# A change to a kernel

A Trainium2 kernel in raw Bass. Each change is traced through the code before it is run; then its result is given, and at the end why.

## The inputs

From the reference program:

~~~python
D_MODEL = 1024
BATCH = 1
SEQ = 512
DEPTH = 1
N_HEADS = 8
N_KV = 2
GQ = N_HEADS // N_KV
HD = 64
Q_WIDTH = N_HEADS * HD
KV_WIDTH = N_KV * HD
WINDOW = 128
BLK = 128
N_FGROUPS = 4
FG_DIM = 128
F_WIDTH = N_FGROUPS * FG_DIM
N_BUCKETS = 32
MAX_DIST = 128
D_FF = 2816
EPS = 1e-6
NEG = -1e30
IN_WIDTH = Q_WIDTH + 2 * KV_WIDTH + F_WIDTH + 2 * D_MODEL
kernel_name = "hybrid_window_gqa_fnet_gated_macaron"
_drawn_inputs = setup_inputs
def setup_inputs(seed: int = 0) -> dict:
    key = jax.random.key(seed)
    ks = jax.random.split(key, 20)
    f32 = jnp.float32
    def w(k, shape, fan_in):
        return jax.random.normal(k, shape, f32) * (fan_in ** -0.5)
    def gain(k, shape):
        return 1.0 + 0.02 * jax.random.normal(k, shape, f32)
    return {
        "x": jax.random.normal(ks[0], (BATCH, SEQ, D_MODEL), f32),
        "g_ffn1": gain(ks[1], (DEPTH, D_MODEL)),
        "w_up1": w(ks[2], (DEPTH, D_MODEL, 2 * D_FF), D_MODEL),
        "w_down1": w(ks[3], (DEPTH, D_FF, D_MODEL), D_FF),
        "g_mix": gain(ks[4], (DEPTH, D_MODEL)),
        "w_in": w(ks[5], (DEPTH, D_MODEL, IN_WIDTH), D_MODEL),
        "b_gate": 0.01 * jax.random.normal(ks[6], (DEPTH, 2 * D_MODEL), f32),
        "sink": 0.5 * jax.random.normal(ks[7], (DEPTH, N_HEADS), f32),
        "rel_bias": 0.5 * jax.random.normal(ks[8], (N_BUCKETS, N_HEADS), f32),
        "w_branch_a": w(ks[9], (DEPTH, Q_WIDTH, D_MODEL), Q_WIDTH),
        "w_branch_b": w(ks[10], (DEPTH, F_WIDTH, D_MODEL), F_WIDTH),
        "w_out": w(ks[11], (DEPTH, D_MODEL, D_MODEL), D_MODEL),
        "g_ffn2": gain(ks[12], (DEPTH, D_MODEL)),
        "w_up2": w(ks[13], (DEPTH, D_MODEL, 2 * D_FF), D_MODEL),
        "w_down2": w(ks[14], (DEPTH, D_FF, D_MODEL), D_FF),
        "g_final": gain(ks[15], (D_MODEL,)),
    }
def setup_inputs(seed=0):
    import zlib
    import numpy as np
    out = dict(_drawn_inputs(seed))
    spreads = {}
    factors = {'g_ffn1': 6.11,
     'g_mix': 7.208,
     'b_gate': 64.0,
     'sink': 8.0,
     'g_ffn2': 7.717,
     'g_final': 8.168}
    for name, (base, spread) in spreads.items():
        noise = np.random.default_rng([zlib.crc32(name.encode()), seed]).standard_normal(out[name].shape)
        drawn = base * np.exp(spread * noise) if base else spread * noise
        out[name] = __import__('jax').numpy.asarray(drawn.astype(out[name].dtype))
    for name, factor in factors.items():
        out[name] = (out[name] * factor).astype(out[name].dtype)
    return out
~~~

## The kernel

This version passes the check below. Parts that the changes do not touch are left out, as marked.

~~~python
from contextlib import ExitStack
import numpy as np
import concourse.bass as bass
from concourse import mybir
F32 = mybir.dt.float32
F32R = mybir.dt.float32r
ACT = mybir.ActivationFunctionType
ALU = mybir.AluOpType
P = 128
SEQ, D_MODEL, D_FF = 512, 1024, 2816
N_HEADS, N_KV, HD = 8, 2, 64
GQ = N_HEADS // N_KV
BLK = WINDOW = 128
N_BUCKETS, MAX_DIST = 32, 128
N_FGROUPS, FG_DIM = 4, 128
Q_WIDTH, KV_WIDTH, F_WIDTH = N_HEADS * HD, N_KV * HD, N_FGROUPS * FG_DIM
EPS, NEG = 1e-6, -1e30
DK = D_MODEL // P
FK = D_FF // P
TB = SEQ // P
# ... lines 21 to 51 left out
NORM_FFN1, NORM_MIX, NORM_FFN2, NORM_FINAL = range(4)
# ... lines 53 to 64 left out
CONV = [7, 8, 9, 1, 2, 3, 4, 5, 6, 0, 10]
NHALF = SEQ // 2
TP = TB // 2
CH_AT = 2 * TP * NHALF
# ... lines 69 to 78 stand in the diff
    rel = np.arange(-WINDOW, WINDOW + 1)
    half = N_BUCKETS // 2
    max_exact = half // 2
    n = np.abs(rel)
# ... lines 83 to 87 left out
def shape_constants():
# ... lines 89 to 98 left out
    onehot = np.zeros((N_BUCKETS, NREL + 1), np.float32)
# ... lines 100 to 169 left out
def build(nc, io):
# ... lines 171 to 177 left out
    bias_rows = nc.dram_tensor("bias_rows", [N_HEADS, SEQ], F32, kind="Internal").ap()
    with ExitStack() as ctx:
# ... lines 180 to 182 left out
        def place(name, shape, dt, offset=None):
            here = at[0] if offset is None else offset
            size = int(np.prod(shape[1:])) * 4
            t = nc.alloc_sbuf_tensor_at(name, shape, dt, offset=here)
            if offset is None:
                at[0] = here + (size + 31) // 32 * 32
            return t, here, (size + 31) // 32 * 32
        cos_t, _, _ = place("cos_t", [P, NHALF + 2], F32)
        consts, _, _ = place("consts", [P, ROWS], F32)
        warm, _, _ = place("warm", [P, 2], F32)
# ... lines 193 to 198 stand in the diff
        sdiff, _, _ = place("sdiff", [P, 2, GQ], F32)
        psumr, _, _ = place("psumr", [P, 2, GQ], F32)
        esink, _, _ = place("esink", [P, 2, GQ], F32)
        den, _, _ = place("den", [P, 2, GQ], F32)
        rden, _, _ = place("rden", [P, 2, GQ], F32)
        at[0] = (at[0] + TILE_AT - 1) // TILE_AT * TILE_AT
        xT, _, _ = place("xT", [P, DK * SEQ], F32)
        h_hi, h_at, _ = place("h_hi", [P, DK * SEQ], F32R)
        h_lo, _, _ = place("h_lo", [P, DK * SEQ], F32R)
        t_sum, _, _ = place("t_sum", [P, 8, HK, HALF], F32, h_at)
        t_lo, _, _ = place("t_lo", [P, 7, HK, HALF], F32R, h_at)
        raw, _, _ = place("raw", [P, SLOTS, DK, P], F32)
        w_hi, _, _ = place("w_hi", [P, SLOTS, DK, P], F32R)
        w_lo, _, _ = place("w_lo", [P, SLOTS, DK, P], F32R)
        rstd, _, _ = place("rstd", [P, SEQ], F32)
        ssum, ssum_at, _ = place("ssum", [P, SEQ], F32)
        sq, _, _ = place("sq", [P, 2, SEQ], F32)
        p1_t, _, p1_size = place("p1_t", [P, 2, HALF], F32, ssum_at)
        u2_t, _, u2_size = place("u2_t", [P, 2, HALF], F32, ssum_at + p1_size)
        u3_t, _, _ = place("u3_t", [P, HALF], F32, ssum_at + p1_size + u2_size)
        ga_t, _, _ = place("ga_t", [P, SEQ], F32)
        gb_t, _, _ = place("gb_t", [P, SEQ], F32)
        ua_t, ua_at, _ = place("ua_t", [P, SEQ], F32)
        ub_t, _, _ = place("ub_t", [P, SEQ], F32)
        bias_row, br_at, _ = place("bias_row", [N_HEADS, SEQ], F32)
        assert br_at + SEQ * 4 == ua_at + 3 * SEQ * 4
        gate_t, up_t = [ga_t, gb_t], [ua_t, ub_t]
        s_a, _, _ = place("s_a", [P, GQ, 3 * BLK], F32, ssum_at)
        s_b, _, _ = place("s_b", [P, GQ, 3 * BLK], F32, ua_at)
        s_t = [s_a, s_b]
        uv_t, _, _ = place("uv_t", [P, 3, SEQ], F32, ssum_at)
        y_t, _, _ = place("y_t", [P, SEQ], F32)
        rows = y_t
        ident, _, _ = place("ident", [P, P], F32)
        ones, _, _ = place("ones", [P, P], F32)
        assert at[0] % (TILE_AT // 2) == 0
        a_hi, act_at, a_size = place("a_hi", [P, FK * SEQ], F32R)
        a_lo, al_at, _ = place("a_lo", [P, FK * SEQ], F32R)
        a_t, _, _ = place("a_t", [P, FK * SEQ], F32, al_at)
        hf_at = al_at + (FK - 2 * DK) * SEQ * 4
        assert FK - 2 * DK >= DIRECT
        hf_hi, _, _ = place("hf_hi", [P, DK * SEQ], F32R, hf_at)
        hf_lo, _, _ = place("hf_lo", [P, DK * SEQ], F32R, hf_at + DK * SEQ * 4)
        t_hi, _, t_size = place("t_hi", [P, 7, HK, HALF], F32R, act_at)
        raw_b, _, raw_size = place("raw_b", [P, SLOTS, DK, P], F32, act_at + t_size)
# ... lines 244 to 247 left out
        x_rows, _, xr_size = place("x_rows", [P, TB, D_MODEL], F32, act_at)
        gain_rows, gr_at, gr_size = place("gain_rows", [DK, P], F32, h_at)
        table_b, tb_at, tb_size = place("table_b", [N_BUCKETS, N_HEADS], F32, gr_at + gr_size)
        onehot, _, _ = place("onehot", [N_BUCKETS, NREL + 1], F32, tb_at + tb_size)
# ... lines 252 to 257 left out
        kp_hi, _ = reuse("kp_hi", [P, N_KV, SEQ], F32R)
        kp_lo, _ = reuse("kp_lo", [P, N_KV, SEQ], F32R)
        v_st, _ = reuse("v_st", [P, N_KV, TB, P], F32R)
# ... lines 261 to 263 left out
        qo_hi, _ = reuse("qo_hi", [P, GQ, SEQ], F32R)
        qo_lo, _ = reuse("qo_lo", [P, GQ, SEQ], F32R)
        fy_hi, _ = reuse("fy_hi", [P, N_FGROUPS, SEQ], F32R)
        fy_lo, _ = reuse("fy_lo", [P, N_FGROUPS, SEQ], F32R)
        tab_at = here[0]
        tab_hi, _ = reuse("tab_hi", [P, TABLE], F32R)
        tab_lo, _ = reuse("tab_lo", [P, TABLE], F32R)
        uv_lo, _ = reuse("uv_lo", [P, 2 * TP, SEQ], F32R)
        tab_raw, _, _ = place("tab_raw", [P, TABLE], F32, bias_at)
        pt_hi, pt_at, pt_size = place("pt_hi", [P, 2, GQ * BLK], F32R, uv_at)
        pt_lo, _, _ = place("pt_lo", [P, 2, GQ * BLK], F32R, uv_at + pt_size)
        mix_b, _, _ = place("mix_b", [P, DK * SEQ], F32, tab_at)
        m_hi, _, m_size = place("m_hi", [P, DK * SEQ], F32R, act_at)
        m_lo, _, _ = place("m_lo", [P, DK * SEQ], F32R, act_at + m_size)
        y_rows, _, _ = place("y_rows", [P, TB, D_MODEL], F32, h_at)
        banks = [ctx.enter_context(nc.psum_tensor(f"bank{i}", [P, SEQ], F32)) for i in range(8)]
        def sem(name):
            return ctx.enter_context(nc.semaphore(name))
        x_landed = [sem(f"x_landed{i}") for i in range(4)]
        gain_landed = sem("gain_landed")
        rows_landed, buckets_landed, sink_landed = sem("rows_landed"), sem("buckets_landed"), sem("sink_landed")
# ... lines 285 to 289 left out
        ident_ready, fills_ready = sem("ident_ready"), sem("fills_ready")
        sum_added, rinv_ready = sem("sum_added"), sem("rinv_ready")
        w_hi_ready, h_hi_ready, sq_ready = sem("w_hi_ready"), sem("h_hi_ready"), sem("sq_ready")
        silu_ready, a_hi_ready, gate_ready = sem("silu_ready"), sem("a_hi_ready"), sem("gate_ready")
        proj_hi_ready, tab_hi_ready, exp_ready = sem("proj_hi_ready"), sem("tab_hi_ready"), sem("exp_ready")
        o_shifted, o_added = sem("o_shifted"), sem("o_added")
# ... lines 296 to 301 stand in the diff
        gain_ready, consts_ready, row_ready = sem("gain_ready"), sem("consts_ready"), sem("row_ready")
        var_ready, diag_ready, rstd_ready = sem("var_ready"), sem("diag_ready"), sem("rstd_ready")
        proj_lo_ready, v_lo_ready, tab_lo_ready = sem("proj_lo_ready"), sem("v_lo_ready"), sem("tab_lo_ready")
# ... lines 305 to 311 left out
        w_used, turned, bias_done = sem("w_used"), sem("turned"), sem("bias_done")
        gain_turned, consts_turned = sem("gain_turned"), sem("consts_turned")
        sum_done, rstd_done, v_turned = sem("sum_done"), sem("rstd_done"), sem("v_turned")
# ... lines 315 to 325 left out
        def tile(t, m):
            if isinstance(m, int):
                return t[:, m * SEQ:(m + 1) * SEQ]
            return t[:, bass.ds(m * SEQ, SEQ)]
# ... lines 330 to 353 left out
        def _(sp):
            def load(g, dst, src, it=0, n=0):
                if g >= SLOTS or n:
                    sp.wait_ge(w_lo_ready, g - SLOTS + 1 + n * it)
                sp.dma_start(dst, src).then_inc(raw_landed[g % SLOTS], 16)
            def up(r, it, j, n=0):
                g = G_UP[r] + j
                col = it * (2 * P) + (j // 2) * P + (j % 2) * D_FF
                cols = slice(col, col + P) if isinstance(it, int) else bass.ds(sp.snap(col), P)
                load(g, raw[:, g % SLOTS, :, :], w_up[r][:, :, cols], it, n)
            def window_loads(r, q, it=0):
                if q == 1:
                    sp.wait_ge(w_lo_ready, G_WIN[r])
                elif q:
                    sp.wait_ge(w_lo_ready, G_WIN[r] + window_count(q - 2, G1) + 1 + 2 * SLOTS * it)
# ... lines 369 to 373 left out
            def down(r, m, j, n=0):
# ... lines 375 to 379 left out
                else:
                    k0, k1 = DOWN_TILES[j][0], DOWN_TILES[j][2]
                    load(g, raw[:, g % SLOTS, 2:4, :], w_down[r][:, k1:k1 + 2, cols], m, n)
                    cols = slice(m * P, (m + 1) * P) if isinstance(m, int) else bass.ds(sp.snap(m * P), P)
                    sp.dma_start(raw[:, g % SLOTS, 0:2, :], w_down[r][:, k0:k0 + 2, cols]).then_inc(down_second, 16)
            xv = x[0].rearrange("(t p) d -> p t d", p=P)
            for c in range(4):
                w = D_MODEL // 4
                sp.dma_start(x_rows[:, :, c * w:(c + 1) * w], xv[:, :, c * w:(c + 1) * w]).then_inc(x_landed[c], 16)
                if c == 0:
                    up(0, 0, 0)
            for r in range(2):
# ... lines 392 to 404 stand in the diff
                        up(r, it, j, SLOTS)
                if r == 1:
                    sp.wait_ge(w_used, G_UP[1])
                window_loads(r, 0)
                window_loads(r, 1)
                with sp.Fori(0, PAIRS // 2 - 1) as it:
                    window_loads(r, 2, it)
                    window_loads(r, 3, it)
                sp.wait_ge(s4_ready, PAIRS * (r + 1))
                for j in range(SLOTS):
                    down(r, 0, j)
                with sp.Fori(1, DK) as m:
# ... lines 417 to 427 left out
                for c in range(GQ):
                    g = G_Q + c
                    load(g, raw[:, g % SLOTS, :, 0:HD], q_cols[:, :, 0, c, :])
                    sp.dma_start(raw[:, g % SLOTS, :, HD:P], q_cols[:, :, 1, c, :]).then_inc(q_second[c], 16)
# ... lines 432 to 441 left out
                with sp.Fori(0, DK // 2) as pair:
                    for i in range(2):
# ... lines 444 to 449 left out
                        sp.dma_start(raw[0:HD, g % SLOTS, 0:GQ, :], wa_v[0, :, :, cols]).then_inc(a_second[i], 16)
# ... lines 451 to 454 left out
            for h in range(2):
                for c in range(2):
                    cols = slice(c * D_MODEL // 2, (c + 1) * D_MODEL // 2)
                    sp.wait_ge(scaled_dve, 2 * h + c + 1)
                    sp.dma_start(ov[:, 2 * h, cols], y_rows[:, 2 * h, cols]).then_inc(out_stored, 16)
            sp.wait_ge(out_stored, 16 * 2 * TB)
        @block.scalar
        def _(act):
            def copy(dst, src, scale=1.0):
                return nc.scalar.activation(dst, src, ACT.Copy, scale=scale)
            def split_hi(g, it=0, n=0):
# ... lines 466 to 478 left out
                    act.wait_ge(a_second[at_a % SLOTS // 2], 16 * turn_ + 16)
                if g >= SLOTS:
                    act.wait_ge(w_used, g - SLOTS + 1 + n * it)
# ... lines 482 to 488 stand in the diff
                else:
                    copy(gate_t[odd][:, :], tile(xT, m), scale=gain(n, m)).then_inc(h_hi_ready, 1)
                square(tile(xT, m), odd, first)
# ... lines 492 to 507 stand in the diff
                elif piece[0] == "s":
                    x_square(piece[1])
                elif piece[0] == "w":
                    split_hi(piece[1])
            def direct_hi(r, j):
                split_hi(G_UP[r] + j)
            def silu(r, d):
# ... lines 515 to 523 stand in the diff
                    act.wait_ge(row_ready, 1)
                    act.dma_start(bias_rows, bias_row[:, :]).then_inc(bias_stored, 16)
                t_rounded(r, T_B11)
                direct_hi(r, 8)
                t_rounded(r, T_1)
                t_rounded(r, T_B21)
                direct_hi(r, 9)
                t_rounded(r, T_2)
                silu(r, 2)
                t_rounded(r, T_4)
                direct_hi(r, 10)
                t_rounded(r, T_3)
                t_rounded(r, T_B22)
                silu(r, 3)
                direct_hi(r, 11)
# ... lines 539 to 623 left out
            def turned_rows(m, odd):
                act.wait_ge(y_turned, m + 1)
                dst = y_rows[:, :, m * P:(m + 1) * P] if isinstance(m, int) else y_rows[:, :, bass.ds(m * P, P)]
                copy(dst, banks[6 + odd][:, :].rearrange("p (t d) -> p t d", t=TB)).then_inc(y_rows_ready, 1)
            def ffn_down(r, it, first=False, last=False, n=2 * SLOTS):
                for j in range(2):
# ... lines 630 to 638 left out
                    nrm = NORM_MIX if r == 0 else NORM_FINAL
# ... lines 640 to 644 left out
            for r in range(2):
# ... lines 646 to 651 left out
                if r == 0:
                    act.wait_ge(consts_ready, 1)
# ... lines 654 to 659 left out
                act.dma_start(tab_raw[:, :], io["tables"]).then_inc(tables_landed, 16)
                for step in mixer_schedule(MIXER_SCALAR):
                    kind = step[0]
                    if kind == "f":
                        grp = step[1]
                        if grp == N_FGROUPS - 1:
# ... lines 666 to 669 left out
                            for nth, i in enumerate((0, 2, 1, 3)):
                                act.wait_ge(uv_formed, nth + 1)
# ... lines 672 to 719 left out
                    elif kind == "exp":
# ... lines 721 to 723 left out
                        for c in range(GQ):
                            sc = s_t[u % 2][:, c, 0:width]
                            nc.scalar.activation(sc, sc, ACT.Exp, bias=negm[:, u % 2, c:c + 1],
                                                 accum_out=psumr[:, u % 2, c:c + 1])
# ... lines 728 to 748 left out
                    elif kind == "sigmoid":
                        pair = step[1]
                        for i in range(2):
                            b = 5 * DK + 2 * pair + i
                            act.wait_ge(out_read, O_B + SLOTS * pair + i + 1)
                            nc.scalar.activation(gate_t[i][:, :], gate_t[i][:, :], ACT.Sigmoid,
                                                 bias=consts[:, b:b + 1]).then_inc(gate_ready, 1)
                def mix(pair, n=SLOTS):
                    for i in range(2):
# ... lines 758 to 761 left out
                        b_gate = consts[:, b + m:b + m + 1] if isinstance(m, int) else consts[:, bass.ds(m + b, 1)]
                        nc.scalar.activation(gate_t[i][:, :], gate_t[i][:, :], ACT.Sigmoid,
                                             bias=b_gate).then_inc(gate_ready, 1)
# ... lines 765 to 770 left out
                for m in range(DK):
                    act.wait_ge(out_read, O_OUT + m + 1)
                    copy(tile(hf_hi, m), tile(xT, m), scale=gain(NORM_FFN2, m)).then_inc(h_hi_ready, 1)
# ... lines 774 to 776 left out
            for h in range(2):
# ... lines 778 to 780 left out
                nc.scalar.activation(sq[:, 1, cols], xT[:, (DK - 1) * SEQ + h * HALF:(DK - 1) * SEQ + (h + 1) * HALF],
                                     ACT.Square).then_inc(last_squared, 1)
# ... lines 783 to 785 left out
                act.wait_ge(rinv_ready, NORM_FINAL + 1 + h)
# ... lines 787 to 795 left out
        def _(dve):
# ... lines 797 to 805 left out
            def new_h_lo(n, m):
                dve.wait_ge(h_hi_ready, m + (DK * n + 1))
                hi_t, lo_t = h_of(n)
                vec.scalar_tensor_tensor(out=tile(lo_t, m), in0=tile(xT, m), scalar=gain(n, m),
                                         in1=tile(hi_t, m).bitcast(F32), op0=ALU.mult,
                                         op1=ALU.subtract).then_inc(h_lo_ready, 1)
            def norm_factors(n):
                mean(n)
                diagonal(n)
                factors(n)
            def diagonal(n):
                dve.wait_ge(rinv_ready, n + 1)
                for t in range(TB):
                    last = vec.tensor_scalar(gb_t[:, t * P:(t + 1) * P], ident[:, :], rinv[:, t:t + 1], None, ALU.mult)
                last.then_inc(diag_ready, 1)
            def factors(n):
                dve.wait_ge(rstd_done, n + 1)
                vec.tensor_copy(rstd[:, :], banks[B_RSTD[n]][:, :]).then_inc(rstd_ready, 1)
# ... lines 824 to 832 stand in the diff
            for piece in X_ORDER:
                m = piece[1]
                if piece[0] == "h":
                    dve.wait_ge(h_hi_ready, m + 1)
# ... lines 837 to 842 stand in the diff
                    split_lo(m)
            def direct_lo(r, j):
                split_lo(G_UP[r] + j)
            def gate(r, d):
                dve.wait_ge(w_used, G_UP[r] + 2 * d + 1)
                vec.tensor_tensor(gate_t[d % 2][:, :], banks[(O_UP[r] + 2 * d) % BANKS][:, :], rstd[:, :],
                                  ALU.mult).then_inc(out_read, 1)
            def up(r, d):
                dve.wait_ge(w_used, G_UP[r] + 2 * d + 2)
                vec.tensor_tensor(up_t[d % 2][:, :], banks[(O_UP[r] + 2 * d + 1) % BANKS][:, :], rstd[:, :],
                                  ALU.mult).then_inc(out_read, 1)
            def swish(r, d):
                dve.wait_ge(out_read, O_UP[r] + 2 * d + 2)
# ... lines 856 to 883 stand in the diff
                direct_lo(r, 7)
                for i in range(HK, DK):
                    normed_h(nrm, i)
                direct_lo(r, 8)
                gate(r, 2)
                up(r, 2)
                swish(r, 2)
                t_rest(r, T_B11)
                t_rest(r, T_2)
                direct_lo(r, 9)
                gate(r, 3)
                t_rest(r, T_B21)
                up(r, 3)
                direct_lo(r, 10)
                swish(r, 3)
# ... lines 899 to 914 left out
            def normed_h(n, m):
                left, right = (T_B11, T_B12) if m < HK else (T_B21, T_B22)
                dst = t_sum[:, left:right + 1:right - left, m % HK, :]
                vec.scalar_tensor_tensor(out=dst, in0=halves(tile(xT, m)), scalar=gain(n, m), in1=halves(rstd[:, :]),
                                         op0=ALU.mult, op1=ALU.mult).then_inc(normed, 1)
# ... lines 920 to 924 left out
            def sums(r, q, it=0):
# ... lines 926 to 930 left out
                vec.tensor_tensor(s13[:, 0:HK, :], a21, a22, ALU.add).then_inc(s13_ready, 1)
# ... lines 932 to 939 left out
            def u2(r, q, it=0):
                dve.wait_ge(p1_ready, PAIRS * r + q + 1 + 2 * it)
                dve.wait_ge(w_used, G_WIN[r] + window_count(q, G0) + 1 + 2 * SLOTS * it)
                vec.tensor_tensor(u2_t[:, q % 2, :], banks[W_Y[q % 2]][:, 0:HALF], p1_t[:, q % 2, :],
                                  ALU.add).then_inc(u2_ready, 1)
            def c2(r, q, it=0):
                dve.wait_ge(w_used, G_WIN[r] + window_count(q, G2) + 1 + 2 * SLOTS * it)
                vec.tensor_tensor(u3_t[:, :], banks[W_Y[q % 2]][:, 0:HALF], p1_t[:, q % 2, :],
                                  ALU.add).then_inc(u3_ready, 1)
                dve.wait_ge(u3_ready, PAIRS * r + q + 1 + 2 * it)
                vec.tensor_tensor(halves(up_t[q % 2][:, :]), halves(banks[z_bank(r, q % 2)][:, :]),
                                  u3_t[:, :].unsqueeze(1).broadcast_to([P, 2, HALF]), ALU.add).then_inc(z_read, 1)
            def c12(r, q, it=0):
                dve.wait_ge(u2_ready, PAIRS * r + q + 1 + 2 * it)
                dve.wait_ge(w_used, G_WIN[r] + window_count(q, G3) + 1 + (q == PAIRS - 1) + 2 * SLOTS * it)
                vec.tensor_tensor(gate_t[q % 2][:, HALF:SEQ], banks[z_bank(r, q % 2)][:, HALF:SEQ], u2_t[:, q % 2, :],
                                  ALU.add).then_inc(c12_ready, 1)
            def swiglu(r, q, it=0):
# ... lines 958 to 960 left out
                vec.tensor_tensor(tile(a_t, DIRECT + q + 2 * it), gate_t[q % 2][:, :], up_t[q % 2][:, :],
                                  ALU.mult).then_inc(win_ready, 1)
# ... lines 963 to 1004 left out
            def residual(n, m, o, scale, it=0, per=0):
                vec.scalar_tensor_tensor(out=tile(xT, m), in0=banks[o % BANKS][:, :], scalar=scale, in1=tile(xT, m),
                                         op0=ALU.mult, op1=ALU.add).then_inc(out_read, 1)
            def ffn_down(r, it, last=False, n=2 * SLOTS):
                nrm = NORM_MIX if r == 0 else NORM_FINAL
# ... lines 1010 to 1022 left out
            for r in range(2):
# ... lines 1024 to 1034 left out
                for step in mixer_schedule(MIXER_VECTOR):
# ... lines 1036 to 1058 left out
                    elif kind == "k":
                        dve.wait_ge(w_used, G_K + 1)
                        vec.tensor_tensor(ga_t[:, ::-1], banks[O_K % BANKS][:, :], rstd[:, :], ALU.mult).then_inc(out_read, 1)
# ... lines 1062 to 1067 left out
                    elif kind == "v":
                        dve.wait_ge(w_used, G_V + 1)
                        vec.tensor_tensor(ua_t[:, ::-1], banks[O_V % BANKS][:, :], rstd[:, :], ALU.mult).then_inc(out_read, 1)
# ... lines 1071 to 1074 left out
                    elif kind == "q_read":
                        c = step[1]
                        dve.wait_ge(w_used, G_Q + c + 1)
                        vec.scalar_tensor_tensor(out=gate_t[(c + 1) % 2][:, :], in0=banks[(O_Q + c) % BANKS][:, :],
                                                 scalar=HD ** -0.5, in1=rstd[:, :], op0=ALU.mult,
                                                 op1=ALU.mult).then_inc(out_read, 1)
# ... lines 1081 to 1111 left out
                    elif kind == "scores":
# ... lines 1113 to 1120 left out
                        vec.tensor_tensor_reduce(
                            out=s_t[b][:, c, 0:width], in0=banks[B_S + c % 2][:, 0:width],
                            in1=bias[:, GQ * kv + c, w0 * BLK:w0 * BLK + width], scale=1.0, scalar=NEG,
                            op0=ALU.add, op1=ALU.max, accum_out=mx[:, b, c:c + 1]).then_inc(s_read, 1)
                    elif kind == "max":
# ... lines 1126 to 1131 left out
                        vec.tensor_scalar(negm[:, b, :], mx[:, b, :], -1.0, None, ALU.mult).then_inc(max_ready, 1)
                        vec.tensor_tensor(sdiff[:, b, :], sk, mx[:, b, :], ALU.subtract).then_inc(max_ready, 1)
                    elif kind == "normalize":
# ... lines 1135 to 1138 left out
                        vec.tensor_tensor(den[:, b, :], psumr[:, b, :], esink[:, b, :], ALU.add).then_inc(den_ready, 1)
# ... lines 1140 to 1150 left out
                    elif kind == "sum":
                        u, kv = step[1], step[1] % N_KV
                        dve.wait_ge(o_shifted, u + 1)
                        vec.tensor_tensor(y_t[half_rows(kv), :], banks[B_O][half_rows(kv), :], y_t[half_rows(kv), :],
                                          ALU.add).then_inc(o_added, 1)
# ... lines 1156 to 1162 left out
                    elif kind == "gate_b":
# ... lines 1164 to 1168 left out
                        vec.tensor_tensor(gate_t[i][:, :], banks[B_B[n % 3]][:, :], rstd[:, :], ALU.mult).then_inc(out_read, 1)
                    elif kind == "take_b":
# ... lines 1171 to 1174 left out
                        vec.tensor_tensor(tile(mix_b, 2 * pair + i), bank[:, :], gate_t[i][:, :],
                                          ALU.mult).then_inc(out_read, 1)
                def mix(pair, n=SLOTS):
                    for i in range(2):
# ... lines 1179 to 1182 left out
                        vec.tensor_tensor(gate_t[i][:, :], banks[o % BANKS][:, :], rstd[:, :], ALU.mult).then_inc(out_read, 1)
                        dve.wait_ge(gate_ready, m + (DK + 1))
                        dve.wait_ge(w_used, g + 2 + n * pair)
                        vec.tensor_tensor(up_t[i][:, :], banks[(o + 1) % BANKS][:, :], gate_t[i][:, :],
                                          ALU.mult).then_inc(out_read, 1)
                        dve.wait_ge(out_read, o + 2 + n * pair)
                        vec.tensor_tensor(up_t[i][:, :], up_t[i][:, :], tile(mix_b, m), ALU.add).then_inc(mixed, 1)
# ... lines 1190 to 1201 left out
            for h in range(2):
# ... lines 1203 to 1205 left out
                vec.scalar_tensor_tensor(out=xT[:, tail], in0=banks[last_bank(h)][:, cols], scalar=0.5, in1=xT[:, tail],
                                         op0=ALU.mult, op1=ALU.add).then_inc(last_updated, 1)
                dve.wait_ge(last_updated, h + 1)
                vec.tensor_scalar(gate_t[1][:, cols], xT[:, tail], gain(NORM_FINAL, DK - 1), None,
                                  ALU.mult).then_inc(last_scaled, 1)
                mean(NORM_FINAL, (2 * h, 2 * h + 2), h)
                dve.wait_ge(rinv_ready, NORM_FINAL + 1 + h)
                dve.wait_ge(y_rows_ready, DK + h)
                t = 2 * h
                for c in range(2):
                    part = y_rows[:, t, c * D_MODEL // 2:(c + 1) * D_MODEL // 2]
                    vec.tensor_scalar(part, part, rinv[:, t:t + 1], None, ALU.mult).then_inc(scaled_dve, 1)
        @block.gpsimd
        def _(pool):
            nc.gpsimd.memset(ident[:, :], 0.0).then_inc(ident_ready, 1)
            pool.wait_ge(ident_ready, 1)
            nc.gpsimd.affine_select(out=ident[:, :], in_=ident[:, :], compare_op=ALU.not_equal, fill=1.0, base=0,
                                    pattern=[[-1, P]], channel_multiplier=1).then_inc(ident_ready, 1)
            nc.gpsimd.memset(ones[:, :], 1.0).then_inc(fills_ready, 1)
            nc.gpsimd.memset(half[:, :], -0.5).then_inc(fills_ready, 1)
# ... lines 1226 to 1235 stand in the diff
                    pool.wait_ge(var_ready, n + 1 + i)
                    nc.gpsimd.tensor_tensor(rinv[:, blocks], var[:, blocks], half[:, blocks],
                                            ALU.pow).then_inc(rinv_ready, 1)
                if n in (NORM_FFN1, NORM_FFN2):
                    r = 0 if n == NORM_FFN1 else 1
# ... lines 1241 to 1257 left out
        def _(pe):
# ... lines 1259 to 1300 left out
            def h_ready(n):
                def wait(k):
                    pe.wait_ge(h_hi_ready, DK * n + k + 1)
# ... lines 1304 to 1312 stand in the diff
                mm.then_inc(sum_done, 1)
            def spread_factors(n):
                pe.wait_ge(diag_ready, n + 1)
                nc.tensor.matmul(banks[B_RSTD[n]][:, :], ones[:, :], gb_t[:, :], start=True, stop=True).then_inc(rstd_done, 1)
            def x_tile(m):
                if m % 2 == 0:
                    pe.wait_ge(x_landed[m // 2], 16)
                if m >= X_BANKS:
                    pe.wait_ge(x_ready, m - X_BANKS + 1)
                for t in range(TB):
                    mm = nc.tensor.transpose(banks[x_bank(m)][:, t * P:(t + 1) * P],
                                             x_rows[:, t, m * P:(m + 1) * P], ident[:, :])
                mm.then_inc(turned, 1)
            def warm_up(count):
                for _ in range(count):
                    nc.tensor.matmul(banks[1][:, 0:P], ones[:, :], ones[:, :], start=True, stop=True)
            pe.wait_ge(fills_ready, 1)
            warm_up(6)
# ... lines 1331 to 1345 stand in the diff
            def ffn_up(r, it, first=False, n=SLOTS):
                nrm = NORM_FFN1 if r == 0 else NORM_FFN2
                for j in range(SLOTS):
                    g, o = G_UP[r] + j, O_UP[r] + j
                    if not first or o - 3 > 0:
# ... lines 1351 to 1364 stand in the diff
                pe.wait_ge(w_hi_ready, ready)
                if q <= 1 and isinstance(it, int):
                    pe.wait_ge(t_hi_ready, len(T_HI_ORDER) * r + T_HI_ORDER.index(t) + 1)
                    pe.wait_ge(t_lo_ready, len(T_LO_ORDER) * r + T_LO_ORDER.index(t) + 1)
                for k in range(HK):
                    nc.tensor.matmul(out_ap, w_hi[:, slot, at_ + k, :], hi[:, k, :], start=first and k == 0, stop=False,
                                     skip_group_check=not first)
                    nc.tensor.matmul(out_ap, w_hi[:, slot, at_ + k, :], lo_[:, k, :], start=False, stop=False,
                                     skip_group_check=not first)
                pe.wait_ge(w_lo_ready, ready)
                for k in range(HK):
                    mm = nc.tensor.matmul(out_ap, w_lo[:, slot, at_ + k, :], hi[:, k, :], start=False, stop=k == HK - 1, skip_group_check=not first)
                return mm
            def last_product(r, q, it=0):
                pe.wait_ge(z_read, PAIRS * r + q + 1 + 2 * it)
                product(r, q, it, G3, 0, T_B22, banks[z_bank(r, q % 2)][:, HALF:SEQ], first=False).then_inc(w_used, 1)
            def pair_frame(r, q, it=0):
# ... lines 1382 to 1392 left out
                product(r, q, it, G1, 0, T_B21, x_ap, first=False).then_inc(c11_done, 1)
# ... lines 1394 to 1400 left out
                product(r, q, it, G2, HK, T_3, y_ap, first=False).then_inc(w_used, 1)
            def a_parts(tiles):
                return lambda k: (tile(a_hi, tiles[k]), tile(a_lo, tiles[k]))
            def turn_rows(m, odd):
                pe.wait_ge(h_hi_ready, m + (DK * NORM_FINAL + 1))
# ... lines 1406 to 1432 left out
            for r in range(2):
# ... lines 1434 to 1589 left out
                with pe.Fori(0, DK // 2) as pair:
                    pe.wait_ge(pt_lo_ready, turn_index(TB * N_KV, 0))
                    for j in range(SLOTS):
                        if j == 1:
                            pe.wait_ge(o_lo_ready, TB * N_KV)
# ... lines 1595 to 1603 left out
                        pe.wait_ge(m_lo_ready, need)
                for j in range(DK):
                    o = O_OUT + j
                    pe.wait_ge(out_read, o - 3)
# ... lines 1608 to 1614 stand in the diff
                    if last_one:
                        pe.wait_ge(last_squared, h + 1)
                    for t in (2 * h, 2 * h + 1):
                        squares = sq[:, 1, t * P:(t + 1) * P] if last_one else ssum[:, t * P:(t + 1) * P]
                        mm = nc.tensor.matmul(banks[B_SUM[NORM_FINAL]][:, 2 * t:2 * t + 2], squares, ones[:, 0:2],
                                              start=not last_one and t == 2 * h, stop=last_one and t == 2 * h + 1)
                mm.then_inc(sum_done, 1)
                pe.wait_ge(last_scaled, h + 1)
                pe.wait_ge(y_rows_ready, DK - 2 + h)
                for t in (2 * h, 2 * h + 1):
                    mm = nc.tensor.transpose(banks[7][:, t * P:(t + 1) * P], gate_t[1][:, t * P:(t + 1) * P],
                                             ident[:, :])
                mm.then_inc(y_turned, 1)
            pe.wait_ge(out_read, O_DOWN[1] + DK - 2)
            for h in range(2):
                for j in range(SLOTS):
# ... lines 1631 to 1633 left out
                    mm = granule(G_END - SLOTS + j, banks[last_bank(h)][:, h * HALF:(h + 1) * HALF], parts,
                                 first=j == 0, last=j == SLOTS - 1, done=False)
# ... lines 1636 to 1644 left out
def kernel(**inputs):
# ... lines 1646 to 1648 left out
    arrays, io = {}, {}
    host = {name: np.ascontiguousarray(inputs[name]) for name in INPUTS}
    host.update(shape_constants())
    for name, a in host.items():
        arrays[f"in_{name}_dram"] = a
        io[name] = nc.dram_tensor(f"in_{name}_dram", a.shape, mybir.dt.from_np(a.dtype), kind="ExternalInput").ap()
    io["out"] = nc.dram_tensor("out_dram", (1, SEQ, D_MODEL), F32, kind="ExternalOutput").ap()
# ... lines 1656 to 1658 left out
~~~

## The check

Each version is built for the chip and then run in the instruction-level simulator with its race detector on. The run must end, and the outputs must be finite and agree with the reference within bounds. A version can fail by a data race, a semaphore race, a deadlock, NaN or inf, wrong values, a read of memory that it has not written, or a refusal by the build. The simulator fills memory that was never written with NaN and refuses most reads of bytes that still belong to an earlier tile.

## Change 1, to the kernel above

~~~diff
--- before.py
+++ after.py
@@ -69,10 +69,9 @@
 TABLE = CH_AT + 2 * FG_DIM
 C_ALL, S_ODD, S_EVEN = slice(P, P + NHALF + 2), slice(0, P), slice(P + NHALF + 1, 2 * NHALF)
 X_BANKS = 6
-X_ORDER = [("h", 0), ("w", 0), ("h", 1), ("h", 2), ("x", 0), ("h", 3), ("h", 4), ("x", 1), ("h", 5),
-           ("h", 6), ("s", 0), ("h", 7), ("x", 2), ("w", 1), ("x", 3), ("x", 4), ("s", 1), ("s", 2),
-           ("s", 3), ("x", 5), ("x", 6), ("x", 7), ("w", 2), ("s", 4), ("s", 5), ("s", 6), ("s", 7),
-           ("w", 3)]
+X_ORDER = [("h", 0), ("w", 0), ("h", 1), ("c", 0), ("h", 2), ("x", 0), ("h", 3), ("h", 4), ("x", 1), ("h", 5),
+           ("s", 0), ("h", 6), ("s", 1), ("h", 7), ("x", 2), ("w", 1), ("x", 3), ("s", 2), ("x", 4), ("s", 3),
+           ("v", 0), ("x", 5), ("x", 6), ("x", 7), ("w", 2), ("d", 0), ("w", 3)]
 NREL = 2 * WINDOW + 1
 ROWS = 4 * DK + 2 * DK
 def t5_buckets():
@@ -193,6 +192,7 @@
         sink, _, _ = place("sink", [P, N_HEADS], F32)
         half, _, _ = place("half", [P, TB], F32)
         var, _, _ = place("var", [P, TB], F32)
+        row_squares, _, _ = place("row_squares", [P, TB], F32)
         rinv, _, _ = place("rinv", [P, TB], F32)
         mx, _, _ = place("mx", [P, 2, GQ], F32)
         negm, _, _ = place("negm", [P, 2, GQ], F32)
@@ -296,6 +296,7 @@
         pt_hi_ready, o_hi_ready, eo_hi_ready = sem("pt_hi_ready"), sem("o_hi_ready"), sem("eo_hi_ready")
         f_copied, uv_hi_ready, edges_ready = sem("f_copied"), sem("uv_hi_ready"), sem("edges_ready")
         cos_copied, y_hi_ready, m_hi_ready = sem("cos_copied"), sem("y_hi_ready"), sem("m_hi_ready")
+        rows_squared = sem("rows_squared")
         last_squared, y_rows_ready, scaled_act = sem("last_squared"), sem("y_rows_ready"), sem("scaled_act")
         w_lo_ready, h_lo_ready, x_ready = sem("w_lo_ready"), sem("h_lo_ready"), sem("x_ready")
         out_read, product_ready, a_lo_ready = sem("out_read"), sem("product_ready"), sem("a_lo_ready")
@@ -392,13 +393,6 @@
                 if r == 0:
                     for j in range(1, SLOTS):
                         up(0, 0, j)
-                    r0 = 0
-                    for name, nr in (("g_mix", DK), ("g_ffn2", DK), ("g_final", DK), ("b_gate", 2 * DK)):
-                        v = io[name] if name == "g_final" else io[name][0]
-                        sp.dma_start(rows[r0:r0 + nr, 0:P], v.rearrange("(r p) -> r p", p=P)).then_inc(rows_landed, 16)
-                        r0 += nr
-                    sp.dma_start(table_b[:, :], io["rel_bias"]).then_inc(buckets_landed, 16)
-                    sp.dma_start(onehot[:, :], io["onehot"]).then_inc(buckets_landed, 16)
                     sp.dma_start(sink[:, :], io["sink"].broadcast_to([P, N_HEADS])).then_inc(sink_landed, 16)
                 with sp.Fori(1 - r, DIRECT // 2) as it:
                     for j in range(SLOTS):
@@ -482,7 +476,7 @@
                 copy(w_hi[:, s, 0:nk, :], raw[:, s, 0:nk, :]).then_inc(w_hi_ready, 1)
             def square_free(n, m):
                 if not isinstance(m, int) or m >= 3:
-                    act.wait_ge(sum_added, m + ((DK - 1) * n - 2))
+                    act.wait_ge(sum_added, m + ((DK - 1) * (n - 1) - 2))
             def residual(n, m, odd, first=False):
                 if n < NORM_FINAL:
                     copy(tile(h_of(n)[0], m), tile(xT, m), scale=gain(n, m)).then_inc(h_hi_ready, 1)
@@ -492,16 +486,27 @@
             def square(src, odd, first):
                 nc.scalar.activation(ssum[:, :] if first else sq[:, odd, :], src, ACT.Square).then_inc(sq_ready, 1)
             act.dma_start(gain_rows[:, :], io["g_ffn1"][0].rearrange("(r p) -> r p", p=P)).then_inc(gain_landed, 16)
+            r0 = 0
+            for name, nr in (("g_mix", DK), ("g_ffn2", DK), ("g_final", DK), ("b_gate", 2 * DK)):
+                v = io[name] if name == "g_final" else io[name][0]
+                act.dma_start(rows[r0:r0 + nr, 0:P], v.rearrange("(r p) -> r p", p=P)).then_inc(rows_landed, 16)
+                r0 += nr
+            act.dma_start(table_b[:, :], io["rel_bias"]).then_inc(buckets_landed, 16)
+            act.dma_start(onehot[:, :], io["onehot"]).then_inc(buckets_landed, 16)
             act.wait_ge(fills_ready, 1)
             nc.scalar.activation(warm[:, :], ones[:, 0:2], ACT.Silu)
             act.wait_ge(gain_ready, 1)
             def x_hi(m):
                 act.wait_ge(turned, m + 1)
                 copy(tile(hf_hi, m), banks[x_bank(m)][:, :], scale=gain(NORM_FFN1, m)).then_inc(h_hi_ready, 1)
-            def x_square(m):
-                act.wait_ge(x_ready, m + 1)
-                square_free(NORM_FFN1, m)
-                square(tile(xT, m), m % 2, m == 0)
+            def x_square(t):
+                if t == 0:
+                    for c in range(4):
+                        act.wait_ge(x_landed[c], 16)
+                else:
+                    act.wait_ge(rows_squared, t)
+                nc.scalar.activation(sq[:, :, :].rearrange("p a b -> p (a b)"), x_rows[:, t, :], ACT.Square,
+                                     accum_out=row_squares[:, t:t + 1]).then_inc(rows_squared, 1)
             for piece in X_ORDER:
                 if piece[0] == "h":
                     x_hi(piece[1])
@@ -515,9 +520,13 @@
                 act.wait_ge(out_read, O_UP[r] + 2 * d + 1)
                 nc.scalar.activation(gate_t[d % 2][:, :], gate_t[d % 2][:, :], ACT.Silu).then_inc(silu_ready, 1)
             def direct_pairs(r):
-                for j in (4, 5, 6):
-                    direct_hi(r, j)
-                silu(r, 0)
+                direct_hi(r, 4)
+                if r == 0:
+                    silu(r, 0)
+                direct_hi(r, 5)
+                direct_hi(r, 6)
+                if r == 1:
+                    silu(r, 0)
                 silu(r, 1)
                 direct_hi(r, 7)
                 if r == 0:
@@ -824,9 +833,16 @@
                 dve.wait_ge(rstd_ready, n + 1)
             def mean(n, blocks=(0, TB), nth=0):
                 t0, t1 = blocks
-                dve.wait_ge(sum_done, n + 1 + nth)
+                dve.wait_ge(sum_done, n + nth)
                 vec.tensor_scalar(var[:, t0:t1], banks[B_SUM[n]][:, 2 * t0:2 * t1:2], 1.0 / D_MODEL, EPS, ALU.mult,
                                   ALU.add).then_inc(var_ready, 1)
+            def constants():
+                dve.wait_ge(consts_turned, 1)
+                vec.tensor_copy(consts[:, DK:ROWS], banks[1][:, 0:ROWS - DK]).then_inc(consts_ready, 1)
+                dve.wait_ge(fills_ready, 3)
+                dve.wait_ge(bias_done, 1)
+                vec.tensor_copy(bias_row[:, P - 1:P - 1 + NREL], banks[0][0:N_HEADS, P:P + NREL]).then_inc(row_ready, 1)
+                dve.wait_ge(consts_ready, 1)
             dve.wait_ge(gain_turned, 1)
             vec.tensor_copy(consts[:, 0:DK], banks[0][:, 0:DK]).then_inc(gain_ready, 1)
             dve.wait_ge(gain_ready, 1)
@@ -837,6 +853,13 @@
                     vec.scalar_tensor_tensor(out=tile(hf_lo, m), in0=banks[x_bank(m)][:, :], scalar=gain(NORM_FFN1, m),
                                              in1=tile(hf_hi, m).bitcast(F32), op0=ALU.mult,
                                              op1=ALU.subtract).then_inc(h_lo_ready, 1)
+                elif piece[0] == "c":
+                    constants()
+                elif piece[0] == "v":
+                    dve.wait_ge(rows_squared, TB)
+                    vec.tensor_scalar(var[:, :], row_squares[:, :], 1.0 / D_MODEL, EPS, ALU.mult, ALU.add).then_inc(var_ready, 1)
+                elif piece[0] == "d":
+                    diagonal(NORM_FFN1)
                 elif piece[0] == "x":
                     vec.tensor_copy(tile(xT, m), banks[x_bank(m)][:, :]).then_inc(x_ready, 1)
                 elif piece[0] == "w":
@@ -856,28 +879,30 @@
                 dve.wait_ge(silu_ready, DIRECT * r + d + 1)
                 vec.tensor_tensor(tile(a_t, d), gate_t[d % 2][:, :], up_t[d % 2][:, :],
                                   ALU.mult).then_inc(product_ready, 1)
-            def constants():
-                dve.wait_ge(consts_turned, 1)
-                vec.tensor_copy(consts[:, DK:ROWS], banks[6][:, 0:ROWS - DK]).then_inc(consts_ready, 1)
-                dve.wait_ge(fills_ready, 3)
-                dve.wait_ge(bias_done, 1)
-                vec.tensor_copy(bias_row[:, P - 1:P - 1 + NREL], banks[7][0:N_HEADS, 0:NREL]).then_inc(row_ready, 1)
-                dve.wait_ge(consts_ready, 1)
             def direct_pairs(r):
                 nrm = NORM_FFN1 if r == 0 else NORM_FFN2
-                direct_lo(r, 4)
-                mean(nrm)
-                direct_lo(r, 5)
-                diagonal(nrm)
-                direct_lo(r, 6)
-                factors(nrm)
-                gate(r, 0)
-                up(r, 0)
-                gate(r, 1)
-                up(r, 1)
-                swish(r, 0)
                 if r == 0:
-                    constants()
+                    factors(nrm)
+                    gate(r, 0)
+                    up(r, 0)
+                    direct_lo(r, 4)
+                    swish(r, 0)
+                    gate(r, 1)
+                    direct_lo(r, 5)
+                    direct_lo(r, 6)
+                    up(r, 1)
+                else:
+                    direct_lo(r, 4)
+                    mean(nrm)
+                    direct_lo(r, 5)
+                    diagonal(nrm)
+                    direct_lo(r, 6)
+                    factors(nrm)
+                    gate(r, 0)
+                    up(r, 0)
+                    gate(r, 1)
+                    up(r, 1)
+                    swish(r, 0)
                 for i in range(HK):
                     normed_h(nrm, i)
                 swish(r, 1)
@@ -1226,10 +1251,10 @@
             nc.gpsimd.memset(bias_row[:, :], NEG).then_inc(fills_ready, 1)
             pool.wait_ge(fills_ready, 3)
             for n in range(4):
-                for m in range(1, DK - 1 if n == NORM_FINAL else DK):
-                    pool.wait_ge(sq_ready, DK * n + m + 1)
+                for m in () if n == NORM_FFN1 else range(1, DK - 1 if n == NORM_FINAL else DK):
+                    pool.wait_ge(sq_ready, DK * (n - 1) + m + 1)
                     if m > 1:
-                        pool.wait_ge(sum_added, (DK - 1) * n + m - 1)
+                        pool.wait_ge(sum_added, (DK - 1) * (n - 1) + m - 1)
                     nc.gpsimd.tensor_tensor(ssum[:, :], ssum[:, :], sq[:, m % 2, :], ALU.add).then_inc(sum_added, 1)
                 for i in range(2 if n == NORM_FINAL else 1):
                     blocks = slice(2 * i, 2 * i + 2) if n == NORM_FINAL else slice(0, TB)
@@ -1304,9 +1329,7 @@
                     pe.wait_ge(h_lo_ready, DK * n + k + 1)
                 return wait
             def sum_squares(n):
-                pe.wait_ge(sum_added, (DK - 1) * (n + 1))
-                if n == NORM_FFN1:
-                    pe.wait_ge(x_ready, DK)
+                pe.wait_ge(sum_added, (DK - 1) * n)
                 for t in range(TB):
                     mm = nc.tensor.matmul(banks[B_SUM[n]][:, 2 * t:2 * t + 2], ssum[:, t * P:(t + 1) * P], ones[:, 0:2],
                                           start=True, stop=True)
@@ -1331,15 +1354,17 @@
             pe.wait_ge(ident_ready, 2)
             pe.wait_ge(gain_landed, 16)
             nc.tensor.transpose(banks[0][:, 0:DK], gain_rows[:, :], ident[0:DK, 0:DK]).then_inc(gain_turned, 1)
-            for m in range(X_BANKS):
+            x_tile(0)
+            x_tile(1)
+            pe.wait_ge(rows_landed, 16 * 4)
+            nc.tensor.transpose(banks[1][:, 0:ROWS - DK], rows[0:ROWS - DK, 0:P], ident[0:ROWS - DK, 0:ROWS - DK]
+                                ).then_inc(consts_turned, 1)
+            pe.wait_ge(buckets_landed, 32)
+            pe.wait_ge(gain_ready, 1)
+            nc.tensor.matmul(banks[0][0:N_HEADS, P:P + NREL + 1], table_b[:, :], onehot[:, :], start=True,
+                             stop=True).then_inc(bias_done, 1)
+            for m in range(2, X_BANKS):
                 x_tile(m)
-            def other_constants():
-                pe.wait_ge(rows_landed, 16 * 4)
-                nc.tensor.transpose(banks[6][:, 0:ROWS - DK], rows[0:ROWS - DK, 0:P], ident[0:ROWS - DK, 0:ROWS - DK]
-                                    ).then_inc(consts_turned, 1)
-                pe.wait_ge(buckets_landed, 32)
-                nc.tensor.matmul(banks[7][0:N_HEADS, 0:NREL + 1], table_b[:, :], onehot[:, :], start=True,
-                                 stop=True).then_inc(bias_done, 1)
             def x_rest(k):
                 if k in (2, 4):
                     x_tile(X_BANKS + k // 2 - 1)
@@ -1351,14 +1376,14 @@
                         pe.wait_ge(out_read, o - 3 + n * it)
                     if first and r == 0 and j >= 2:
                         pe.wait_ge(x_ready, DK)
+                    if first and r == 0 and j < 2:
+                        pe.wait_ge(consts_ready if j else row_ready, 1)
                     granule(g, banks[o % BANKS][:, :], hf_parts, it=it, n=n, by_tile=first and j == 0,
                             x_ready_at=h_ready(nrm) if first and j == 0 else None,
                             between=x_rest if first and r == j == 0 else
-                            (lambda: spread_factors(nrm)) if first and j == 3 else None)
-                    if first and j == 2:
+                            (lambda: spread_factors(nrm)) if first and j == 2 + r else None)
+                    if first and r == 1 and j == 2:
                         sum_squares(nrm)
-                        if r == 0:
-                            other_constants()
             def product(r, q, it, group, at_, t, out_ap, first=True):
                 slot, hi, lo_ = pair_slot(r, group), t_hi[:, t, :, :], t_lo[:, t, :, :]
                 ready = G_WIN[r] + window_count(q, group) + 1 + 2 * SLOTS * it
@@ -1608,7 +1633,7 @@
                     granule(G_OUT + j, banks[o % BANKS][:, :], lambda k: (tile(m_hi, k), tile(m_lo, k)),
                             x_ready_at=mixed_ready if j == 0 else None, by_tile=j == 0)
             def finish(h):
-                pe.wait_ge(sum_added, (DK - 1) * (NORM_FINAL + 1) - 1)
+                pe.wait_ge(sum_added, (DK - 1) * NORM_FINAL - 1)
                 if h:
                     pe.wait_ge(var_ready, NORM_FINAL + 1)
                 for last_one in (False, True):
~~~

### Trace

1. Hunks in order.
- `X_ORDER`: adds ("c",0), ("v",0), ("d",0); "s" now runs t = 0..3.
- New `row_squares` [P, TB] and semaphore `rows_squared`.
- The loads of `rows`, `table_b`, `onehot` move from SP to the head of ACT (`rows_landed`, `buckets_landed`).
- `square_free`, pool loop, `sum_squares`, `finish`, `mean`: counts of `sum_added`, `sq_ready`, `sum_done` drop by one norm.
- `x_square`: squares `x_rows[:, t, :]` into `sq`, accumulating into `row_squares`.
- ACT `direct_pairs`: `silu(0,0)` earlier.
- DVE `constants` moves into `X_ORDER`, reads banks 1 and 0; new "v" and "d" steps; `direct_pairs(0)` reordered.
- PE: constants transpose to bank 1, bias matmul to bank 0 columns 128..385, after `x_tile(1)`; new waits in `ffn_up`; `spread_factors` at j = 2 + r.

2. Counts. Norm 0 no longer increments `sq_ready`, `sum_added` or `sum_done`. Pool at n=1, m=1 waits `sq_ready` ≥ 2; at n=3, m=6 it waits 16+7 = 23. `sum_added` totals 7, 14, 20. `sum_squares(1)` waits 7, `sum_squares(2)` 14, `finish` 7·3−1 = 20. `square_free(1,3)` waits 1, the add of m=1 that frees `sq[:,1]`; `square_free(3,7)` waits 19. `sum_done`: n=1 gives 1, n=2 gives 2, finish gives 3 and 4; `mean` waits 1, 2, 3, 4. `var_ready` still gets one increment for norm 0, from "v". All of these agree.

3. Moved DMAs against aliases. `gain_rows`, `table_b`, `onehot` sit at `h_at`, shared with `h_hi`, `t_sum`, `t_lo`. For norm 0 the hi part goes to `hf_hi`; the first write at `h_at` shown is `normed_h` on DVE, after `constants` has waited `bias_done`. `rows` is `y_t`, with no earlier user. Waits of 64 and 32 are the full totals, so no partial count meets them.

4. Bank 0. The gain transpose writes columns 0..7, DVE copies them and raises `gain_ready`; the bias matmul waits `gain_ready` ≥ 1 first. Columns 128..385 fit in 512. DVE reads 128..384 on partitions 0..7 after `bias_done`. `ffn_up` j=0 waits `row_ready` before its granule, j=1 waits `consts_ready`. That pairing fits banks 0 and 1 for o = 0, 1. `x_bank` is left out; `X_BANKS = 6` and the wait `x_ready ≥ DK` for j ≥ 2 point to banks 2..7.

5. Bank 1. `warm_up` writes it on PE earlier; the PSUM page of the Trainium skill states that matmuls start and complete in program order, so the transpose lands after. The copy reads 40 columns, all written by a [40,128] transpose. Closed by `dve.wait_ge(consts_turned, 1)`.

6. Deadlock in the opening? DVE order: h0, w0, h1, c0, h2. c0 needs `fills_ready` ≥ 3, `consts_turned` and `bias_done`, which need only DMAs, `gain_ready` and Pool's `fills_ready` and `ident_ready`. PE then turns tiles 2..5 and waits `row_ready`, raised in c0. `x_tile(6)` needs `x_ready` ≥ 1 (x0, after h2), `x_tile(7)` needs ≥ 2 (x1, after h4). ACT s0 precedes h6 and needs only DMAs. v0 needs 4 squares; s3 on ACT follows w1, a first-use slot. d0 needs `rinv_ready` ≥ 1 from pool, which now skips the adds and waits `var_ready` ≥ 1. `spread_factors(0)` inside granule 2 needs `diag_ready` from d0, which follows w2 and needs nothing from granule 2. No cycle.

7. Deadlock in `direct_pairs(0)`? DVE: `factors` (`rstd_done`), gate0, up0, then `direct_lo(4)`. PE j=0 of the loop trip waits `out_read` ≥ 4−3 = 1 (gate0). ACT: hi4, silu0 (needs `out_read` ≥ 1, given by gate0), hi5, hi6, silu1 (≥ 3, gate1 precedes lo5). `swish(0)` waits `out_read` ≥ 2 and `silu_ready` ≥ 1, both reachable. hi6 waits `w_used` ≥ 3 and its load waits `w_lo_ready` ≥ 3. PE granule 7 waits `out_read` ≥ 4 from up1, whose own wait is `w_used` ≥ 4. The `out_read` order gate0, up0, gate1, up1 is unchanged. Every wait is met.

8. `gb_t` reuse. d0 writes it, PE reads it, `gate(0,1)` overwrites it after `factors` waited `rstd_done`. Closed by that wait.

9. Bank `B_RSTD[0]` is now written during granule 2. Its value is left out. The x banks are free after `pe.wait_ge(x_ready, DK)`, which j=2 carries; x copies follow the h reads on DVE. Granule 3 writes bank 3 without waiting `rstd_ready`, as before the change the spread sat inside granule 3 itself, so that bank is not 3. Granules 4 onward wait `out_read` ≥ 1, after `factors`.

10. `x_square` values and legality. Partition p of `x_rows[:, t, :]` is token t·128+p, the same layout as the former bank sums, so `var[:, t]` keeps its meaning. `sq` flattened is 2·512 = 1024 floats, equal to `D_MODEL`. The four `x_landed` waits precede t=0; each rewrite of `sq` waits `rows_squared` ≥ t. The increment sits on the activation itself, and "v" waits for 4. `accum_out` to an fp32 SBUF column has the form used by the Exp step. Whether the accumulator restarts on each instruction, the Trainium skill does not say.

11. Who overwrites `sq` next? `p1_t` (2·256 floats), `u2_t` and `u3_t` start at `ssum_at` and reach into `sq`; DVE writes `u2_t`, `u3_t` after "v" waited `rows_squared` ≥ 4. The writer of `p1_t` is left out; it covers only `ssum` bytes.

12. Who overwrites `x_rows`? It lies at `act_at`, 16 KiB, shared with `a_hi`, `t_hi` (7·4·256·4 = 28672 bytes); `raw_b` starts past that. The new readers are ACT squares. `t_hi` writers (`t_rounded`) follow `normed_h` through DVE, hence "v". `a_hi` writes follow `product_ready` from `swish`, also after "v". PE transposes finish before `x_ready` = 8. Those bodies are left out, but the DVE chain orders them. `window_loads` target `raw_b` after `w_lo_ready`.

13. Removed waits. `sum_squares(0)` carried `x_ready ≥ DK`; `ffn_up` j ≥ 2 keeps it. ACT `x_square` carried `x_ready` and `square_free`; ACT no longer reads `xT` here. `mean(0)` no longer delays DVE; `rstd` is guarded by `rstd_ready` in `factors`. The `bias_row` store on ACT still waits `row_ready`, and c0 waits `fills_ready` ≥ 3 before writing it. `gain(n, m)` for norm 0 reads `consts[:, 0:DK]`, apart from the c0 columns.

14. Space. `row_squares` adds 32 bytes before the round-up to `TILE_AT`, whose value is left out; the small tiles sum to about 1.6 KiB, so a boundary crossing cannot be formed from the printed lines.

15. Weighing. Counts agree, no wait cycle appears, and every new access has an ordering line. The riskiest are the bias matmul into bank 0, closed by `pe.wait_ge(gain_ready, 1)` and the `row_ready` wait, and the reads of `x_rows` under its aliases, closed by `dve.wait_ge(rows_squared, TB)`. Residual doubt lies in unseen `x_bank`, `B_RSTD` and `granule`. The version is expected to pass.

Verdict before the run: it passes the check (chance of passing: 77 in 100).

### Result

The version passed the check. It also gave the right result on a Trainium2 chip.

## Why change 1 passed

A near version failed with a data race:

~~~text
RaceCondition: Single-core race (core 0)
WRITE(sq_74) without proper synchronization with prior op WRITE(sq_74) which is Activation instruction #16, but this WRITE is only synchronized with Activation instructions through #12.
Prior Instruction I-643 : ACT Activation wait:S[x_landed3]>=16 out=[dt.float32@sq_74_set:[[1024, 128], [1, 1024]], dt.float32@row_squares_55_set:[[4, 128], [1, 1]]] in=[dt.float32@x_rows_96_set:[[4096, 128], [1, 1024]], 0, 1, 0] func=ActivationFunctionType.Square  update:S[rows_squared]++1
[cut]
~~~

From that version to this one:

~~~diff
--- before.py
+++ after.py
@@ -504,4 +504,6 @@
                     for c in range(4):
                         act.wait_ge(x_landed[c], 16)
+                else:
+                    act.wait_ge(rows_squared, t)
                 nc.scalar.activation(sq[:, :, :].rearrange("p a b -> p (a b)"), x_rows[:, t, :], ACT.Square,
                                      accum_out=row_squares[:, t:t + 1]).then_inc(rows_squared, 1)
~~~

The weak spot is `x_square`. All four squares run on ScalarE and write the same 2·512 = 1024 floats of `sq`; only their `row_squares` column differs. The line `act.wait_ge(rows_squared, t)` holds square t until square t−1 has completed, because `then_inc(rows_squared, 1)` sits on the activation itself.

Without that line the near version raced. The prior write, I-643, carries the `x_landed3` wait, so it is the t = 0 square. The later write is cut from the message and is likely t = 1. Only `("h", 6)` lies between the two on ScalarE, and the message counts synchronization through #12, short of #16. Before the change, `square_free` guarded reuse of the `sq` halves.

The deciding rule comes from the message: two Activation writes to the same bytes need a wait or an explicit drain between them, even on one engine. The Trainium skill page "PSUM — Partial Sum Buffer" calls the ScalarE queue strict FIFO, and "VectorE: DVE Perf Modes" warns about a same-engine read after a write. Neither covers a write after a write, so the message asks for more than they state. No printed line reads these `sq` values, so harm on a chip is unlikely; not run.

Among the waits that hold the remaining new accesses are `pe.wait_ge(gain_ready, 1)`, the `row_ready` and `consts_ready` waits, and `dve.wait_ge(rows_squared, TB)`.

The trace in hindsight. Step 10 decided it: "each rewrite of `sq` waits `rows_squared` ≥ t" is the line the near version lacked, though step 15 ranked other accesses as riskier.

Steps 4, 7 and 9 rested on left-out values (`x_bank`, `O_UP`, `G_UP`, `SLOTS`, `B_RSTD`, `granule`). Steps 11 and 12 took `HALF` = 256 and `HK` = 4 and relied on unseen writers of `p1_t`, `t_hi` and `a_hi`. The pass shows no race from these and no lack of space (step 14). The right result on the chip settles, for these inputs, the accumulator doubt of step 10.

To carry over. When a change makes repeated ScalarE activations write one scratch tile only to obtain `accum_out`, check that each one comes after a wait that covers the previous one's completion, or after an explicit drain; the race detector counts the unused output as a write, and the shared queue does not satisfy it.
